# Modulated network of retention, masked attention and feed-forward layers, then hybrid blocks

A Trainium2 kernel in Tile, and a series of changes to it. Each change is traced through the code, then its result is given.

`build` runs `Prog` twice: a recording pass collects the weight plan, and the second pass emits instructions while streaming weights through three `wst` buffers and splitting each non-raw tile into a high and a low part in the four-buffer `wh` and `wl` tags. TensorE multiplies the split parts in three passes per product (`mm3`), and 71 named SBUF slots of 128 by 512 are handed out and returned by `slot` and `free`. In `start`, twelve raw `wms` tiles give the first modulation columns through TensorE, while queued closures in `self.bg` compute the other columns on VectorE from `mst` tiles. `mod_params` then adds the bias and, for scale groups, adds one and multiplies by the norm gain. Tile derives the waits between engines from the order in which the code reads and writes each tile.

## The inputs

The reference program's inputs, by name, type and shape:

~~~text
x: float32 [1, 256, 1024]
c: float32 [1, 1024]
ctx: float32 [1, 256, 1024]
c_ctx: float32 [1024]
w_mod: float32 [2, 1024, 9216]
b_mod: float32 [2, 9216]
norm_g: float32 [2, 3, 1024]
ffn_w_in: float32 [2, 2, 1024, 5632]
ffn_w_out: float32 [2, 2, 2816, 1024]
ret_w_in: float32 [1, 1024, 6144]
ret_w_out: float32 [1, 2048, 1024]
ret_gn_g: float32 [1, 2048]
ret_decay_f: float32 [1, 4]
ret_decay_b: float32 [1, 4]
nat_w_qkv: float32 [1, 1024, 3072]
nat_w_o: float32 [1, 1024, 1024]
nat_rpb: float32 [1, 16, 15, 31]
pool_w: float32 [0, 4, 256, 256]
pool_scale: float32 [0, 1024]
swa_w_qkv: float32 [0, 1024, 1536]
swa_w_o: float32 [0, 1024, 1024]
swa_sink: float32 [0, 16]
final_norm_g: float32 [1024]
positions_2: int32 [1, 256]
rel_bias_2: float32 [32, 8]
norm_mix_pre_2: float32 [2, 1024]
norm_mix_post_2: float32 [2, 1024]
norm_mlp_pre_2: float32 [2, 1024]
norm_mlp_post_2: float32 [2, 1024]
w_in_2: float32 [2, 1024, 6560]
diff_lambda_2: float32 [2, 4, 64]
diff_subln_2: float32 [2, 128]
mla_q_norm_2: float32 [2, 256]
mla_w_uq_2: float32 [2, 256, 768]
mla_kv_norm_2: float32 [2, 128]
mla_w_ukv_2: float32 [2, 128, 1024]
w_branch_2: float32 [2, 3, 512, 1024]
w_out_2: float32 [2, 1024, 1024]
w_up_2: float32 [2, 1024, 4096]
w_down_2: float32 [2, 4096, 1024]
~~~

## The kernel

This version passes the check below. Parts that the changes do not touch are left out, as marked.

~~~python
import math
from contextlib import ExitStack
from functools import partial
from types import SimpleNamespace
import numpy as np
import concourse.bass as bass
from concourse import mybir
F32 = mybir.dt.float32
F32R = mybir.dt.float32r
BF = mybir.dt.bfloat16
I32 = mybir.dt.int32
AF = mybir.ActivationFunctionType
OP = mybir.AluOpType
AX = mybir.AxisListType
D = 1024
NK = 8
FH = 22
EPS = 1e-6
NEG = -1e30
NSLOT = 71
LAM_INIT = [0.8 - 0.6 * math.exp(-0.3 * l) for l in range(2)]
class _Nop:
    def __getattr__(self, name):
        return self
    def __call__(self, *a, **k):
        return self
    def __getitem__(self, i):
        return self
    def __iter__(self):
        return iter(())
NOP = _Nop()
class _Pinned:
    def __init__(self, tc, engine):
        self.tc, self.engine = tc, engine
    def __getattr__(self, name):
        f = getattr(self.engine, name)
        def g(*a, **k):
            return self.tc.keep_in_program_order(f(*a, **k))
        return g
class Pipe:
    def __init__(self):
        self.units = []
        self.pending = []
        self.spacing = 1
        self.credit = 1.0
    def add(self, stages):
        self.units.append(list(stages))
    def tick(self):
        if self.pending and self.credit >= 1 and self.pending[0][1]():
            self.add(self.pending.pop(0)[0])
            self.credit -= 1
        self.credit = min(self.credit + 1.0 / self.spacing, 1.5)
        for u in self.units:
            f = u.pop(0)
            if f:
                f()
        self.units = [u for u in self.units if u]
        return bool(self.units or self.pending)
class Prog:
    def __init__(self, nc, tc, ctx, io, plan):
        self.io = io
        self.tc = tc
        self.rec = plan is None
        self.plan = [] if plan is None else plan
        if self.rec:
            self.nc = self.pinned = NOP
        else:
            self.nc = nc
            self.pinned = SimpleNamespace(vector=_Pinned(tc, nc.vector), scalar=_Pinned(tc, nc.scalar),
                                          tensor=_Pinned(tc, nc.tensor), gpsimd=nc.gpsimd, sync=_Pinned(tc, nc.sync))
            pool = lambda n, b, **k: ctx.enter_context(tc.tile_pool(name=n, bufs=b, **k))
            self.cpool = pool("const", 1)
            self.spool = pool("slots", 1)
            self.wst = pool("wst", 3)
            self.wsp = pool("wsp", 4)
            self.mst = pool("mst", 2)
            self.junkp = pool("junk", 1)
            self.sm = pool("small", 3)
            self.pp = pool("psum", 8, space=bass.MemoryType.PSUM)
            self.dpool = pool("dram", 1, space=bass.MemoryType.DRAM)
        self.free_slots = list(range(NSLOT))
        self.where = {}
        self.nget = self.ndma = self.nsplit = 0
        self.staged = {}
        self.ready = {}
        self.bg = []
        self.tail256 = False
        self.pool_lo = (14, 15)
        self.acc = self.acc_last = None
    def const(self, name, shape, dt=F32):
        if self.rec:
            return NOP
        return self.cpool.tile(shape, dt, name=name)
    def small(self, n, dt=F32):
        if self.rec:
            return NOP
        return self.sm.tile([128, n], dt, name=f"sm{n}")
    def psum(self):
        if self.rec:
            return NOP
        return self.pp.tile([128, 512], F32, name="ps")
    def slot(self, dt=F32):
        if self.rec:
            return NOP
        i = self.free_slots.pop(0)
        t = self.spool.tile([128, 512], dt, name=f"s{i}")
        self.where[id(t)] = (i, t)
        return t
    def rslot(self):
        return self.slot(F32R)
    def free(self, *ts):
        if self.rec:
            return
        for t in ts:
            i, _ = self.where.pop(id(t))
            self.free_slots.append(i)
    STAGE = 3
    SPLIT = 4
    def _dma_to(self, n):
        while self.ndma < min(n, len(self.plan)):
            ap, a, b, _ = self.plan[self.ndma]
            t = self.wst.tile([128, 1024], F32, name="wst")
            v = t[:, :a * b].rearrange("p (a b) -> p a b", a=a)
            self.nc.sync.dma_start(v, ap)
            self.staged[self.ndma] = v
            self.ndma += 1
    def ensure(self, n):
        if self.rec:
            return
        n = min(self.nget + n, len(self.plan))
        while self.nsplit < n:
            i = self.nsplit
            if self.plan[i][3]:
                if i > self.nget:
                    break
                self._dma_to(i + 1)
                self.ready[i] = self.staged.pop(i)
                self.nsplit += 1
                continue
            self._dma_to(i + 1)
            v = self.staged.pop(i)
            a, b = self.plan[i][1:3]
            h = self.wsp.tile([128, 1024], F32R, name="wh")
            l = self.wsp.tile([128, 1024], F32R, name="wl")
            h = h[:, :a * b].rearrange("p (a b) -> p a b", a=a)
            l = l[:, :a * b].rearrange("p (a b) -> p a b", a=a)
            self.nc.scalar.activation(h, v, AF.Copy)
            (self.nc.gpsimd if i in self.pool_lo else self.nc.vector).tensor_sub(l, v, h.bitcast(F32))
            self.ready[i] = (h, l)
            self.nsplit += 1
            self._dma_to(self.nsplit + self.STAGE)
    def get(self, ap, a, b, raw=False, ahead=2):
        if self.rec:
            self.plan.append((ap, a, b, raw))
            return (NOP, NOP)
        assert self.plan[self.nget][1:] == (a, b, raw), (self.nget, a, b)
        self.ensure(1 if raw else 1 + ahead)
        r = self.ready.pop(self.nget)
        self.nget += 1
        if self.bg and not raw and ahead:
            self.bg.pop(0)()
        return r
    def drain_bg(self):
        while self.bg:
            self.bg.pop(0)()
    def mm3(self, out, w, x, start, stop):
        mm = self.nc.tensor.matmul
        mm(out, w[0], x[0], start=start, stop=False)
        mm(out, w[0], x[1], start=False, stop=False)
        mm(out, w[1], x[0], start=False, stop=stop)
    def gemm(self, out, w, xs, k0=0, nk=None, first=True, last=True):
        nk = nk or len(xs)
        for i in range(nk):
            self.mm3(out, (w[0][:, i], w[1][:, i]), xs[k0 + i],
                     first and i == 0, last and i == nk - 1)
    def lead(self, src, halves, mm):
        for i, hv in enumerate(halves):
            src.stats(hv)
            src.bcast(hv)
            for k in range(NK):
                src.make(k, hv)
                if i + 1 < len(halves):
                    if k == 3:
                        src.stats(halves[i + 1])
# ... lines 185 to 188 left out
    def group(self, chunks, halves, src):
        accs = [self.psum() for _ in chunks]
        def mm(k, hv):
            _, a, b = hv
            hi, lo = src.x[k]
            for p, w in zip(accs, chunks):
                self.mm3(p[:, a:b], (w[0][:, k], w[1][:, k]), (hi[:, a:b], lo[:, a:b]), k == 0, k == NK - 1)
        self.lead(src, halves, mm)
        return src.x, accs
    def tail(self, halves, steps, src):
# ... lines 199 to 201 left out
        for i, f in enumerate(s):
            f()
            if i == (0 if len(s) == 3 else 1):
                src.stats(halves[0])
            if i == (1 if len(s) == 3 else 2):
                src.bcast(halves[0])
                src.make(0, halves[0])
                src.make(1, halves[0])
    def split(self, hi, lo, src, scale=None):
        nc = self.nc
        if scale is None:
            nc.scalar.activation(hi, src, AF.Copy)
            nc.vector.tensor_sub(lo, src, hi.bitcast(F32))
        else:
            nc.scalar.activation(hi, src, AF.Copy, scale=scale)
            nc.vector.scalar_tensor_tensor(lo, src, scale, hi.bitcast(F32), op0=OP.mult, op1=OP.subtract)
    def st_add(self, src, a, b, last=False):
        nc = self.nc
        if self.acc is None:
            self.acc = self.slot()
            nc.scalar.activation(self.acc[:, a:b], src, AF.Square)
        else:
            sq = self.slot()
            nc.scalar.activation(sq[:, a:b], src, AF.Square)
            if last:
                self.acc_last = sq
            else:
                nc.vector.tensor_add(self.acc[:, a:b], self.acc[:, a:b], sq[:, a:b])
                self.free(sq)
    def pow_rstd(self, out, src, n, inv):
        self.nc.vector.tensor_scalar(out, src, inv, EPS, op0=OP.mult, op1=OP.add)
        self.nc.gpsimd.tensor_tensor(out, out, self.mhalf[:, :n], op=OP.pow)
    def st_rstd(self, a, b, last=True):
        nt = (b - a) // 128
        r = self.small(4)
        def sums(x):
            ps = self.psum()
            for t in range(nt):
                self.nc.tensor.matmul(ps[:, t:t + 1], x[:, a + t * 128:a + (t + 1) * 128], self.ones[:, :1],
                                      start=True, stop=True)
            return ps[:, :nt]
        if self.acc_last is None:
# ... lines 244 to 250 left out
        if last:
            self.free(*[x for x in (self.acc, self.acc_last) if x is not None])
            self.acc = self.acc_last = None
        return r
    def bcast(self, r, nt):
        rb = self.psum()
        for t in range(nt):
            self.nc.tensor.matmul(rb[:, t * 128:(t + 1) * 128], r[:, t:t + 1].to_broadcast([128, 128]),
                                  self.ident, start=True, stop=True)
        return rb
    def ada(self, l, j, halves):
        prog, nc = self, self.nc
        T = halves[-1][2]
        class Src:
            def __init__(self):
                self.x = [None] * NK
                self.r, self.rb, self.done = {}, {}, set()
                self.tiles = []
            def stats(self, hv):
                v, a, b = hv
                if v not in self.r:
                    self.r[v] = prog.st_rstd(a, b, b == T)
            def bcast(self, hv):
                v, a, b = hv
                if v not in self.rb:
                    self.rb[v] = prog.bcast(self.r[v], (b - a) // 128)
            def make(self, k, hv):
# ... lines 278 to 281 left out
                if self.x[k] is None:
                    self.x[k] = prog.rslot(), prog.rslot()
                    self.tiles.extend(self.x[k])
                    self.x[k] = tuple(t[:, :T] for t in self.x[k])
                hi, lo = self.x[k]
                u = prog.slot()
                gs, sh = prog.mp(l, j, 1, k, v), prog.mp(l, j, 0, k, v)
                nc.vector.scalar_tensor_tensor(u[:, a:b], prog.h[k][:, a:b], gs, self.rb[v][:, :b - a],
                                               op0=OP.mult, op1=OP.mult)
                nc.scalar.activation(hi[:, a:b], u[:, a:b], AF.Identity, bias=sh)
                nc.vector.scalar_tensor_tensor(lo[:, a:b], u[:, a:b], sh, hi.bitcast(F32)[:, a:b],
                                               op0=OP.add, op1=OP.subtract)
                prog.free(u)
        return Src()
    def mp(self, l, j, kind, k, v):
        return self.P[l][:, 3 * j + kind, k, v:v + 1]
    def mod_tiles(self, l, group):
        j = group // 3
        nv = 2 if l == 0 or group in (0, 1, 2, 3, 4) else 1
        out = [(l, group, k, nv) for k in range(NK)]
        return out
    def queue_mod(self, groups, skip=0, params=True):
        if self.rec:
            return
        tiles = [x for l, g in groups for x in self.mod_tiles(l, g)][skip:]
        state = {"next": 0, "st": {}}
        def dma(n):
            while state["next"] < min(n, len(tiles)):
                l, g, k, nv = tiles[state["next"]]
                t = self.mst.tile([128, 1024], F32, name="mst")
                self.pinned.sync.dma_start(t, self.io["wm"][l, g * NK + k])
                state["st"][state["next"]] = t
                state["next"] += 1
        def one(i):
            def f():
                dma(i + 2)
                l, g, k, nv = tiles[i]
                t = state["st"].pop(i)
                for v in range(nv):
                    junk = self.junkp.tile([128, 1024], BF, name="junk")
                    self.pinned.vector.scalar_tensor_tensor(
                        junk, t, 1.0, self.sb[:, v], op0=OP.mult, op1=OP.mult,
                        accum_out=self.P[l][:, g, k, v:v + 1])
                if params and k == NK - 1:
                    self.mod_params(l, g, nv)
            return f
        self.bg += [one(i) for i in range(len(tiles))]
    def mod_params(self, l, g, nv):
        nc = self.nc
        p = self.P[l][:, g, :, :nv]
        nc.vector.tensor_add(p, p, self.bm[:, l, g, :].unsqueeze(2).to_broadcast([128, NK, nv]))
        j, kind = divmod(g, 3)
        if kind == 1:
            nc.vector.scalar_tensor_tensor(p, p, 1.0, self.ng[:, l, j, :].unsqueeze(2).to_broadcast([128, NK, nv]),
                                           op0=OP.add, op1=OP.mult)
        elif kind == 2 and j != 1:
            nc.vector.tensor_scalar(p, p, 0.5, None, op0=OP.mult)
    def ffn(self, l, f, j, halves, src, nxt, hook=None):
        nc, io = self.nc, self.io
        T = halves[-1][2]
        G = []
        def evac(a, b):
            s = self.slot()
            nc.scalar.activation(s[:, :T], a[:, :T], AF.Silu)
            nc.vector.tensor_mul(s[:, :T], s[:, :T], b[:, :T])
# ... lines 347 to 362 left out
        for m in range(2, FH):
# ... lines 364 to 369 left out
            evac(*ab)
            if T == 256 and m in hook:
                hook[m]()
        self.free(*src.tiles)
        parts = ((0, 8), (8, 8), (16, 6))
        for m in range(NK - 1 if T == 512 else NK):
# ... lines 376 to 379 left out
            if m == NK - 1:
                self.ensure(3)
            self.residual(l, j, m, p, halves, True)
            if m == 1 and hook and T == 512:
                hook()
            if m >= 1 and T == 256:
                src = src2 = nxt() if m == 1 else src2
                for k in range(m + 1):
                    src.make(k)
        if T == 512:
# ... lines 390 to 392 left out
            def steps(hv):
                _, a, b = hv
                g = [(t[0][:, a:b], t[1][:, a:b]) for t in G]
                def step(w, k0, n):
                    def fn():
                        self.gemm(p[:, a:b], w, g, k0, n, k0 == 0, k0 == 16)
                        if k0 == 16:
                            self.residual(l, j, m, p, [hv], True)
                    return fn
                return [step(w, k0, n) for w, (k0, n) in zip(ws, parts)]
            src = nxt()
            self.tail(halves, steps, src)
            self.ensure(1)
        if T == 512:
            self.free(*[t for g in G for t in g])
# ... lines 408 to 410 left out
    def residual(self, l, j, m, p, halves, stats):
        for v, a, b in halves:
            self.nc.vector.scalar_tensor_tensor(self.h[m][:, a:b], p[:, a:b], self.mp(l, j, 2, m, v),
                                                self.h[m][:, a:b], op0=OP.mult, op1=OP.add)
        if stats:
            a, b = halves[0][1], halves[-1][2]
            self.st_add(self.h[m][:, a:b], a, b, m == NK - 1 and b - a == 256 and self.tail256)
    def ret_tables(self):
        nc, io = self.pinned, self.io
        d, z, s, t = (self.small(8) for _ in range(4)) if not self.rec else (NOP,) * 4
        lg = self.const("lg", [128, 8])
        w = [self.const(f"lgw{i}", [128, 8]) for i in range(5)]
# ... lines 423 to 444 left out
        for h in range(4):
            f, b = slice(h, h + 1), slice(4 + h, 5 + h)
            row = []
            for jt in range(2):
                x = dif[:, jt * 256:jt * 256 + 256]
# ... lines 450 to 456 left out
                self.free(u)
                row.append(tab)
            tabs.append(row)
        self.free(dif)
        self.tabs = tabs
    def ret(self, l, j, src, nxt):
        nc, io = self.nc, self.io
        HV = [(0, 0, 256), (1, 256, 512)]
        tabs = self.tabs
        cs = self.slot()
        nc.sync.dma_start(cs.rearrange("p (a b) -> p a b", a=2), io["rope"])
        gn = self.const("gn", [128, 16])
        nc.sync.dma_start(gn, io["gn"])
        cos, sin = cs[:, :256], cs[:, 256:]
        H = [dict() for _ in range(4)]
# ... lines 472 to 489 left out
        def qk(h):
# ... lines 491 to 494 left out
            else:
                ps = []
                for i in range(2):
# ... lines 498 to 501 left out
                    if i == 0:
                        H[h]["q"] = rope(ps[0], ps[1], 1.0)
            if "q" not in H[h]:
                H[h]["q"] = rope(ps[0], ps[1], 1.0)
            H[h]["k"] = rope(ps[2], ps[3], 1.0 / 16)
        def tokmajor(i, h):
            ps = [self.psum() for _ in range(4)]
            for c in range(4):
                w = self.get(io["rvg"][i, h, :, 2 * c:2 * c + 2], 2, 512)
                for n in range(2):
                    k = 2 * c + n
                    for t in range(4):
                        x = xs[k] if not self.rec else (NOP, NOP)
                        ts = slice(t * 128, t * 128 + 128)
                        self.mm3(ps[t], (x[0][:, ts], x[1][:, ts]), (w[0][:, n], w[1][:, n]), k == 0, k == NK - 1)
            return ps
        def v(h):
            H[h]["v"] = []
            for p in tokmajor(0, h):
                hi, lo = self.rslot(), self.rslot()
                self.split(hi, lo, p)
                H[h]["v"].append((hi, lo))
        def g(h):
            H[h]["g"] = []
            for p in tokmajor(1, h):
                t = self.slot()
                nc.scalar.activation(t, p, AF.Silu)
                H[h]["g"].append(t)
        def scores(h):
            H[h]["a"] = []
            for jt in range(4):
# ... lines 533 to 535 left out
                for d in range(2):
                    kk, qq = H[h]["k"][d], H[h]["q"][d]
                    self.mm3(p[:, :n], (kk[0][:, js], kk[1][:, js]), (qq[0][:, :n], qq[1][:, :n]), d == 0, d == 1)
                tab = tabs[h][jt % 2] if not self.rec else NOP
                s, hi, lo = self.slot(), self.rslot(), self.rslot()
                nc.vector.tensor_mul(s[:, :n], p[:, :n], tab[:, 256:] if jt < 2 else tab)
# ... lines 542 to 546 left out
        def o(h):
# ... lines 548 to 551 left out
            for it in range(4):
                p = self.psum()
                jts = range(4) if it < 2 else (2, 3)
                for n, jt in enumerate(jts):
                    A, V = H[h]["a"][jt], H[h]["v"][jt]
                    i = slice(it * 128, it * 128 + 128)
                    self.mm3(p, (A[0][:, i], A[1][:, i]), V, n == 0, n == len(jts) - 1)
                nc.vector.bn_stats(st[:, it], p)
                nc.vector.bn_aggr(mv[:, it], st[:, it])
# ... lines 561 to 583 left out
            def part(w, m, hv, stats):
                a, b = hv[0][1], hv[-1][2]
                n = m % 2
                p = self.psum()
                self.gemm(p[:, a:b], (w[0][:, 4 * n:4 * n + 4], w[1][:, 4 * n:4 * n + 4]),
                          [(t[0][:, a:b], t[1][:, a:b]) for t in H[h]["yT"]])
                self.residual(l, j, m, p, hv, stats)
# ... lines 591 to 618 left out
    def nat(self, l, j, src, nxt):
        nc, io = self.nc, self.io
        LC = [(0, 0, 256), (1, 256, 512)]
# ... lines 622 to 625 left out
        V = [[] for _ in range(4)]
        def vout(n, ps):
            for t in range(4):
                hi, lo = self.rslot(), self.rslot()
                self.split(hi, lo, ps[t])
                V[t].append((hi, lo))
        def vmm(ps, t, k, w, i):
            ts = slice(t * 128, t * 128 + 128)
            self.mm3(ps[t], (xs[k][0][:, ts], xs[k][1][:, ts]), (w[0][:, i], w[1][:, i]), k == 0, k == NK - 1)
        ps = [self.psum() for _ in range(4)]
        ws = [self.get(io["nv"][0, :, 2 * c:2 * c + 2], 2, 512, ahead=0) for c in range(4)]
        def mm(k, hv):
            for t in (0, 1) if hv[0] == 0 else (2, 3):
                vmm(ps, t, k, ws[k // 2], k % 2)
# ... lines 640 to 650 left out
        def proj_k(p):
            w = self.get(io["nqk"][1, p], NK, 128)
            a = self.psum()
            self.gemm(a, w, xs)
            hi, lo = self.rslot(), self.rslot()
            self.split(hi, lo, a)
            Kt[p] = (hi, lo)
        def proj_q(p):
            w = self.get(io["nqk"][0, p], NK, 128)
            a = self.psum()
            self.gemm(a[:, :256], w, [(x[0][:, :256], x[1][:, :256]) for x in xs])
            Q[p] = [self.rslot(), self.rslot()]
            for i, t in enumerate(Q[p]):
                r, z = slice(64 * i, 64 * i + 64), slice(64 - 64 * i, 128 - 64 * i)
                nc.gpsimd.memset(t.bitcast(F32)[z], 0.0)
                self.split(t[r, :256], t[r, 256:], a[r, :256], 0.125)
# ... lines 667 to 736 left out
        def wo(k):
            for a, w in zip(acc, ws):
                self.mm3(a[:, :256], (w[0][:, k], w[1][:, k]), (O[k][:, :256], O[k][:, 256:]), k == 0, k == NK - 1)
# ... lines 740 to 753 left out
        L = [(0, 0, 256)]
# ... lines 755 to 765 left out
    def prep2(self):
# ... lines 767 to 775 left out
        rv = self.dpool.tile([8, 384], F32, name="rv") if not self.rec else NOP
# ... lines 777 to 804 left out
        MAGIC = 12582912.0
# ... lines 806 to 858 left out
    def pair(self):
        t = self.rslot()
        self.pairs.append(t)
        return t[:, :256], t[:, 256:]
# ... lines 863 to 869 left out
            def stats(self, hv):
                pass
            bcast = stats
            def make(self, k, hv):
                hsrc(k)
                g = prog.n2[:, l, n, k:k + 1]
                hi, lo = self.x[k] = prog.pair()
                h = prog.h[k][:, :256]
                nc.scalar.activation(hi, h, AF.Copy, scale=g)
                nc.vector.scalar_tensor_tensor(lo, h, g, hi.bitcast(F32), op0=OP.mult, op1=OP.subtract)
                prog.st_add(h, 0, 256)
            def rstd(self):
                return prog.st_rstd(0, 256)
            def settle(self):
                pass
# ... lines 885 to 891 left out
            def stats(self, hv):
                pass
# ... lines 894 to 923 left out
            def settle(self):
                rb = prog.bcast(self.r1, 2)
                for k in range(NK):
                    h = prog.h[k][:, :256]
                    nc.vector.scalar_tensor_tensor(h, h, prog.fg[:, k:k + 1], rb[:, :256], op0=OP.mult, op1=OP.mult)
        return Src()
    def rms_rows(self, r):
        rb = self.bcast(r, 2)
        t = self.slot()
        self.nc.scalar.activation(t[:, :256], rb[:, :256], AF.Copy)
        return t
    def post(self, l, n, Y):
        nc = self.nc
        r = self.st_rstd(0, 256)
        rb = self.bcast(r, 2)
        def src(k):
            y = Y[k // 2][:, 256 * (k % 2):256 * (k % 2) + 256] if not self.rec else NOP
            nc.vector.scalar_tensor_tensor(y, y, self.n2[:, l, n, k:k + 1], rb[:, :256], op0=OP.mult, op1=OP.mult)
            nc.vector.tensor_add(self.h[k][:, :256], self.h[k][:, :256], y)
            if k == NK - 1:
                self.free(*Y)
        return src
    def block2(self, l, src):
# ... lines 947 to 952 left out
        QK = {}
        def fm(m):
            w = self.get(io["w2"][l, m], NK, 128)
            p = self.psum()
            self.gemm(p[:, :256], w, xs)
            return p
        def scaled(p, s):
            nc.vector.tensor_mul(s[:, :256], p[:, :256], rb[:, :256])
        def qk(name, m):
            qk_out(name, fm(m))
# ... lines 963 to 1074 left out
        BR = {}
# ... lines 1076 to 1101 left out
        def scores(q, k):
            p = self.psum()
            for qt in range(2):
                a = qt * 128
                self.mm3(p[:, qt * 256:qt * 256 + 256], (q[:, a:a + 128], q[:, 256 + a:384 + a]),
                         (k[:, :256], k[:, 256:]), True, True)
            return p
        def pv(out, v, c, t):
            for kt in range(2):
                vv = v[kt] if not self.rec else (NOP, NOP)
                q = slice(256 * kt, 256 * kt + 256)
                self.mm3(out, (vv[0][:, c], vv[1][:, c]), (t[0][:, q], t[1][:, q]), kt == 0, kt == 1)
        def diff(h):
            u = {}
            def S():
# ... lines 1117 to 1121 left out
                (s1, m1), (s2, m2) = o
                if self.rec:
                    q = []
                nc.vector.tensor_scalar(m2[:, 6:8], m2[:, 4:6], self.neglam[:, l:l + 1], None, op0=OP.mult)
# ... lines 1126 to 1131 left out
            def T():
                u["t"] = transposed(u["s"])
                self.free(u["s"])
            def V():
                p = self.psum()
                pv(p[:, :256], QK["dv"], slice(h * 128, h * 128 + 128), u["t"])
                self.free(*u["t"])
                o, sq = self.slot(), self.slot()
                nc.scalar.activation(o[:, :256], p[:, :256], AF.Copy)
                nc.scalar.activation(sq[:, :256], p[:, :256], AF.Square)
                u["o"], u["sq"] = o, sq
            def N():
                p = self.psum()
                for t in range(2):
                    nc.tensor.matmul(p[:, t:t + 1], u["sq"][:, 128 * t:128 * t + 128], self.ones[:, :1],
                                     start=True, stop=True)
                u["r"] = self.small(4)
                self.pow_rstd(u["r"][:, :2], p[:, :2], 2, 1.0 / 128)
                self.free(u["sq"])
# ... lines 1151 to 1160 left out
        def norm_p(s, sm):
            for i, (a, b) in enumerate(((0, 128), (128, 384))):
                nc.vector.tensor_scalar(s[:, a:b], s[:, a:b], sm[:, 4 + i:5 + i], None, op0=OP.mult)
        def moba(h):
            u = {}
            def S():
                q, k = QK[f"bq{h}"], QK[f"bk{h}"]
                p = scores(q, k)
                s, sm = softmax(p, self.bias[4 + h], 128 ** -0.5, 1.0)
                norm_p(s, sm)
                self.free(q, k)
                u["s"] = s
            def T():
                u["t"] = transposed(u["s"])
                self.free(u["s"])
            def V():
                p = self.psum()
                pv(p[:, :256], QK["bv"], slice(h * 128, h * 128 + 128), u["t"])
                self.free(*u["t"])
                t = self.rslot()
                self.split(t[:, :256], t[:, 256:], p[:, :256])
                BR[1, h] = t
# ... lines 1183 to 1186 left out
            def S():
                q, k = QK[f"mq{h}"], QK[f"mk{h}"]
                p = scores(q, k)
                s, sm = softmax(p, self.bias[8 + h], 1.0, 96 ** -0.5)
                norm_p(s, sm)
                self.free(q, k)
                u["s"] = s
            def T():
                u["t"] = transposed(u["s"])
                self.free(u["s"])
# ... lines 1197 to 1209 left out
        GT = []
        def gate(i):
            p = fm(20 + i)
            s = self.slot() if i % 2 == 0 else GT[-1]
            if i % 2 == 0:
                GT.append(s)
            o = s[:, 256 * (i % 2):256 * (i % 2) + 256] if not self.rec else NOP
            nc.vector.tensor_mul(o, p[:, :256], rb[:, :256])
            nc.scalar.activation(o, o, AF.Tanh, scale=0.5)
        pipe = Pipe()
        def do(f, *args):
            f(*args)
            pipe.tick()
# ... lines 1223 to 1230 left out
        units += [(mla, h, "mv", f"mk{h}") for h in range(8)] + [(moba, h, "bv", f"bk{h}") for h in range(4)]
        pipe.pending = [(f(h), (lambda a=a, b=b: a in QK and b in QK)) for f, h, a, b in units]
        pipe.spacing = 2.5
        tok("dv", 0, pipe.tick)
# ... lines 1235 to 1250 left out
        M = []
        for mp in range(4):
# ... lines 1253 to 1260 left out
            for b in range(3):
                g = GT[b * 4 + mp] if not self.rec else NOP
                nc.vector.scalar_tensor_tensor(g, g, 1.0, ps[b], op0=OP.add, op1=OP.mult)
            g = [GT[b * 4 + mp] if not self.rec else NOP for b in range(3)]
            nc.vector.tensor_add(g[0], g[0], g[1])
            nc.vector.tensor_add(g[0], g[0], g[2])
# ... lines 1267 to 1273 left out
        Y = self.outs(io["wo2"][l], [(0, 8)], M)
        self.free(*[x for mp in range(4) for x in QK[f"m{mp}"]])
        return self.xplain(l, 2, self.post(l, 1, Y))
    def outs(self, W, parts, X):
        nc = self.nc
        Y = []
        for m in range(NK):
            p = self.psum()
            for i, (k0, n) in enumerate(parts):
                w = self.get(W[m, :, k0:k0 + n], n, 128)
                self.gemm(p[:, :256], w, X, k0, n, i == 0, i == len(parts) - 1)
            if m == NK - 1:
                self.ensure(3)
            if m % 2 == 0:
                Y.append(self.slot())
            y = Y[-1][:, 256 * (m % 2):256 * (m % 2) + 256]
            nc.scalar.activation(y, p[:, :256], AF.Copy)
            self.st_add(p[:, :256], 0, 256, m == NK - 1)
        return Y
    def mlp2(self, l, src):
# ... lines 1294 to 1314 left out
                for a in acc:
                    evac(a)
            evac(p)
        self.free(*xt, rb)
        Y = self.outs(io["wdn"][l], [(k, 8) for k in (0, 8, 16, 24)], U)
        self.free(*ut)
        return self.xplain(l + 1, 0, self.post(l, 3, Y))
    def start(self):
        nc, io = self.nc, self.io
        c = self.const
        cr = [self.slot() for _ in range(4)]
        for i in range(4):
            nc.sync.dma_start(cr[i][:1, :], io["cb"][:, i // 2, 512 * (i % 2):512 * (i % 2) + 512])
        sp = c("sp", [128, NK, 2])
        nc.sync.dma_start(sp, io["cp"])
        self.ident = c("ident", [128, 128])
        self.ones = c("ones", [128, 2])
        self.mhalf = c("mhalf", [128, 8])
        nc.vector.memset(self.ones, 1.0)
        nc.vector.memset(self.mhalf, -0.5)
        self.h = [self.slot() for _ in range(NK)]
        nc.scalar.activation(sp, sp, AF.Silu)
        self.sb = c("sb", [128, 2, 1024])
        for v in range(2):
            for i in range(2):
                ps = self.psum()
                nc.tensor.matmul(ps, self.ones[:1, :1].to_broadcast([1, 128]), cr[2 * v + i][:1, :],
                                 start=True, stop=True)
                nc.scalar.activation(self.sb[:, v, 512 * i:512 * i + 512], ps, AF.Silu)
        self.free(*cr)
        self.P = [c(f"P{l}", [128, 9, NK, 2]) for l in range(2)]
        self.queue_mod([(0, 1)], 4, False)
        row = [self.slot() for _ in range(3)]
        pt = self.psum()
        for n in range(3):
            ps = self.psum()
            for q in range(4):
                w = self.get(io["wms"][n, :, 2 * q:2 * q + 2], 2, 512, raw=True)
                for i in range(2):
                    k = 2 * q + i
                    nc.tensor.matmul(ps[:2, :], sp[:, k], w[:, i], start=k == 0, stop=k == NK - 1) \
                        if not self.rec else None
                if (4 * n + q) % 3 == 1 and self.bg:
                    self.bg.pop(0)()
                if n == 0 and q == 1:
                    nc.gpsimd.dma_start(self.ident, io["ident"])
                    self.ng = c("ng", [128, 2, 3, NK])
                    nc.gpsimd.dma_start(self.ng, io["ng"])
                    self.bm = c("bm", [128, 2, 9, NK])
                    nc.gpsimd.dma_start(self.bm, io["bm"])
                if 4 * n + q < NK:
                    nc.sync.dma_start(self.h[4 * n + q], io["hx"][:, 4 * n + q])
                if n == 2:
                    for k in (2 * q, 2 * q + 1):
                        self.st_add(self.h[k], 0, 512)
            nc.scalar.activation(row[n][:2, :], ps[:2, :], AF.Copy)
            for k in range(4):
                o = 8 * n + 2 * k
                nc.tensor.matmul(pt[:, o:o + 2], row[n][:2, k * 128:(k + 1) * 128], self.ident[:2, :2],
                                 start=True, stop=True)
        nc.vector.tensor_copy(self.P[0][:, 0].rearrange("p a b -> p (a b)"), pt[:, :16])
        nc.vector.tensor_copy(self.P[0][:, 1, :4].rearrange("p a b -> p (a b)"), pt[:, 16:24])
        self.mod_params(0, 0, 2)
        self.mod_params(0, 1, 2)
        self.free(*row)
    def run(self, stop=None):
        nc, io = self.nc, self.io
        LC = [(0, 0, 256), (1, 256, 512)]
        L = [(0, 0, 256)]
        self.start()
        self.queue_mod([(0, g) for g in (2, 3, 4, 5, 6, 7, 8)])
        ada = lambda l, j, hv: (lambda: self.ada(l, j, hv))
        src = ada(0, 0, LC)()
        src = self.ffn(0, 0, 0, LC, src, ada(0, 1, LC), self.ret_tables)
        if stop == "ffn0":
            return self.dump()
        self.drain_bg()
        self.queue_mod([(1, g) for g in (0, 1, 2, 3, 4, 5, 6, 7, 8)])
        src = self.ret(0, 1, src, ada(0, 2, LC))
        if stop == "ret":
            return self.dump()
        src = self.ffn(0, 1, 2, LC, src, ada(1, 0, LC))
        if stop == "ffn1":
            return self.dump()
        src = self.ffn(1, 0, 0, LC, src, ada(1, 1, LC))
        if stop == "ffn2":
            return self.dump()
        self.drain_bg()
        self.tail256 = True
        src = self.nat(1, 1, src, ada(1, 2, L))
        if stop == "nat":
            return self.dump()
        src = self.ffn(1, 1, 2, L, src, self.first_src, {4: self.prep2, 16: self.prep2_bias})
        if stop == "ffn3":
            return self.dump()
        nl = 1 if stop == "s0" else 2
        for l in range(nl):
            src = self.mlp2(l, self.block2(l, src))
        for k in range(NK):
            src.h(k)
            nc.sync.dma_start(io["out"][:, k], self.h[k][:, :256])
    def dump(self):
        self.drain_bg()
        if not self.rec:
            for k in range(NK):
                self.nc.sync.dma_start(self.io["out"][:, k], self.h[k])
def layout(inputs):
    f = lambda a: np.ascontiguousarray(a)
    g = {k: np.asarray(v) for k, v in inputs.items()}
    o = {}
    h = np.concatenate([g["x"][0], g["ctx"][0]], 0)
    o["hx"] = f(h.T.reshape(NK, 128, 512).transpose(1, 0, 2))
    c2 = np.stack([g["c"][0], g["c_ctx"]])
    o["cb"] = f(c2[None])
    o["cp"] = f(c2.reshape(2, NK, 128).transpose(2, 1, 0))
    o["anti"] = np.ascontiguousarray(np.eye(128, dtype=np.float32)[::-1])
    o["ident"] = np.eye(128, dtype=np.float32)
    o["ng"] = f(g["norm_g"].reshape(2, 3, NK, 128).transpose(3, 0, 1, 2))
    o["bm"] = f(g["b_mod"].reshape(2, 9, NK, 128).transpose(3, 0, 1, 2))
    wm = g["w_mod"]
    o["wms"] = f(wm[0][:, :1536].reshape(NK, 128, 3, 512).transpose(2, 1, 0, 3))
    o["wm"] = f(wm.transpose(0, 2, 1).reshape(2, 72, 128, 1024))
    col = lambda w, nk: w.reshape(w.shape[:-2] + (nk, 128, w.shape[-1] // 128, 128))
    tiles = lambda w, nk: f(np.moveaxis(col(w, nk), (-4, -3, -2, -1), (-2, -3, -4, -1)))
    o["win"] = tiles(g["ffn_w_in"], NK)
    o["wout"] = tiles(g["ffn_w_out"], FH)
    w = tiles(g["ret_w_in"][0][:, :2048], NK)
    o["rqk"] = w.reshape(2, 8, 128, NK, 128)
    w = g["ret_w_in"][0][:, 2048:].reshape(NK, 128, 2, 4, 512)
    o["rvg"] = f(w.transpose(2, 3, 1, 0, 4))
    w = g["ret_w_out"][0].reshape(4, 4, 128, 4, 2, 128)
    o["rwo"] = f(w.transpose(0, 3, 2, 4, 1, 5).reshape(4, 4, 128, 8, 128))
    o["gn"] = f(g["ret_gn_g"][0].reshape(16, 128).T)
    o["dec"] = f(np.concatenate([g["ret_decay_f"][0], g["ret_decay_b"][0]])[None])
    i = np.arange(256, dtype=np.float32)
    o["dif"] = f((i[None, :] - i[:, None]).reshape(2, 128, 256).transpose(1, 0, 2))
    inv = np.float32(10000.0) ** (-np.arange(0, 256, 2, dtype=np.float32) / np.float32(256))
    ang = (inv[:, None] * i[None, :]).astype(np.float32).astype(np.float64)
    o["rope"] = f(np.stack([np.cos(ang), np.sin(ang)], 1).astype(np.float32))
    w = g["nat_w_qkv"][0]
    o["nqk"] = tiles(w[:, :2048], NK).reshape(2, 8, 128, NK, 128)
    o["nv"] = f(w[:, 2048:].reshape(NK, 128, 2, 512).transpose(2, 1, 0, 3))
    o["nwo"] = tiles(g["nat_w_o"][0], NK)
    c0 = np.clip(np.arange(64) - 8, 0, 48)
    cc = np.arange(64)
# ... lines 1460 to 1464 left out
    b = np.where(inw[None, None, :, None, :], b, np.float32(0))
    o["rpb"] = f(b.reshape(16, 128, 384))
    o["natmask"] = f(np.concatenate([m, m], 0))
    o["relb"] = g["rel_bias_2"]
# ... lines 1469 to 1476 left out
    o["tri"] = f(np.where(k > 128 + q, NEG, 0.0).astype(np.float32))
    o["pos"] = f(g["positions_2"]).astype(np.int32, copy=False).reshape(1, 256)
    iv = (10000.0 ** (-np.arange(16, dtype=np.float32) * np.float32(2.0) / np.float32(32))).astype(np.float32)
    rc = np.zeros((128, 4), np.float32)
    rc[64:, 0] = np.tile(iv, 4)
# ... lines 1482 to 1485 left out
    o["ropecol"] = rc
    o["lam"] = f(g["diff_lambda_2"].reshape(1, 512))
    cv = lambda a: a.reshape(2, NK, 128).transpose(2, 0, 1)
    o["n2"] = f(np.stack([cv(g[n + "_2"]) for n in
                          ("norm_mix_pre", "norm_mix_post", "norm_mlp_pre", "norm_mlp_post")], 2))
    o["fg"] = f(g["final_norm_g"].reshape(NK, 128).T)
    o["sv"] = f(np.concatenate([g["diff_subln_2"][None], g["mla_q_norm_2"].reshape(2, 2, 128).transpose(1, 0, 2),
                                g["mla_kv_norm_2"][None]], 0).transpose(2, 1, 0))
    m = np.arange(128)
# ... lines 1495 to 1499 left out
    fm = np.concatenate([w[..., 3072:3456], kt, w[..., 0:1024], w[..., 1536:2560], w[..., 3488:]], -1)
    o["w2"] = tiles(fm, NK)
    v = np.stack([w[..., 1024:1536], w[..., 2560:3072]], 1)
    o["w2v"] = f(v.reshape(2, 2, NK, 128, 512).transpose(0, 1, 3, 2, 4))
    uq = g["mla_w_uq_2"].reshape(2, 256, 8, 96)
    uq = np.concatenate([uq, uq[..., 80:96], uq[..., 64:80]], -1)
    o["uq"] = f(uq.reshape(2, 2, 128, 8, 128).transpose(0, 2, 3, 1, 4).reshape(2, 128, 16, 128))
    kv = g["mla_w_ukv_2"].reshape(2, 128, 8, 128)
    o["ukn"] = f(np.concatenate([kv[..., :64], np.zeros_like(kv[..., 64:])], -1))
    o["ukv"] = f(kv[..., 64:].reshape(2, 128, 1, 512))
    w = g["w_branch_2"].reshape(2, 3, 4, 128, 4, 2, 128)
    o["wbr"] = f(w.transpose(0, 1, 4, 3, 5, 2, 6).reshape(2, 3, 4, 128, 8, 128))
    o["wo2"] = tiles(g["w_out_2"], NK)
    o["wup"] = tiles(g["w_up_2"], NK)
    o["wdn"] = tiles(g["w_down_2"], 32)
    return o
def build(nc, tc, ctx, io, stop=None):
    p = Prog(nc, tc, ctx, io, None)
    p.run(stop)
    q = Prog(nc, tc, ctx, io, p.plan)
    q.run(stop)
def kernel(**inputs):
    import concourse.bacc as bacc
    import concourse.tile as tile
    from concourse.bass_utils import run_bass_kernel_spmd
    nc = bacc.Bacc("TRN2", target_bir_lowering=False, num_devices=1)
    arrays, io = {}, {}
    for name, a in layout(inputs).items():
        arrays["in_" + name] = a
        io[name] = nc.dram_tensor("in_" + name, a.shape, mybir.dt.from_np(a.dtype), kind="ExternalInput").ap()
    io["out"] = nc.dram_tensor("out_0", (128, NK, 256), F32, kind="ExternalOutput").ap()
# ... lines 1531 to 1533 left out
    got = np.asarray(r.results[0]["out_0"])
    return np.ascontiguousarray(got.transpose(2, 1, 0).reshape(1, 256, 1024))
~~~

## The check

Each version is built for the chip and then run in the instruction-level simulator with its race detector on. The run must end, and the outputs must be finite and agree with the reference within bounds. A version can fail by a data race (a PSUM bank conflict among them), a semaphore race, a deadlock, NaN or inf, wrong values, a read of memory that it has not written, or a refusal by the build. The simulator fills memory that was never written with NaN and refuses most reads of bytes that still belong to an earlier tile. Tile gives a tile its slot at its first write; tiles of one tag take their slots in the order in which the code first writes them, while other ready work may be reordered; a deadlock over slots is found when the kernel is built.

## Change 1, to the kernel above

~~~diff
--- before.py
+++ after.py
@@ -1333,6 +1333,8 @@
         nc.vector.memset(self.ones, 1.0)
         nc.vector.memset(self.mhalf, -0.5)
         self.h = [self.slot() for _ in range(NK)]
+        for k in range(NK):
+            nc.sync.dma_start(self.h[k], io["hx"][:, k])
         nc.scalar.activation(sp, sp, AF.Silu)
         self.sb = c("sb", [128, 2, 1024])
         for v in range(2):
@@ -1362,10 +1364,8 @@
                     nc.gpsimd.dma_start(self.ng, io["ng"])
                     self.bm = c("bm", [128, 2, 9, NK])
                     nc.gpsimd.dma_start(self.bm, io["bm"])
-                if 4 * n + q < NK:
-                    nc.sync.dma_start(self.h[4 * n + q], io["hx"][:, 4 * n + q])
-                if n == 2:
-                    for k in (2 * q, 2 * q + 1):
+                if n == 1 and q == 0:
+                    for k in range(NK):
                         self.st_add(self.h[k], 0, 512)
             nc.scalar.activation(row[n][:2, :], ps[:2, :], AF.Copy)
             for k in range(4):
~~~

All eight input loads into `self.h` move to just after the slots are taken, and all eight `st_add` calls move to the single point `n == 1 and q == 0`. Two things are to be checked: whether each `self.h[k]` is still loaded exactly once before `st_add` reads it, and whether the slots `st_add` takes for `acc` and `sq` at that point are distinct from the live `row` slots.

The added loop issues `nc.sync.dma_start(self.h[k], io["hx"][:, k])` for k from 0 to 7. The deleted lines under `if 4 * n + q < NK:` held the only other such load in `start`, so each slot is loaded once. `cr` took indices 0 to 3 and `self.h` took 4 to 11, each the first tile of its tag, so no load waits for an earlier holder. The `st_add` calls are traced at trip 4 of 12, after all eight loads, and read columns 0 to 512, which is the whole tile loaded. Tile makes each `AF.Square` activation wait for its load to complete.

`self.free(*cr)` appends 0 to 3 at the end of `free_slots`, so `row` pops 12, 13 and 14. The first `st_add` pops 15 for `acc` and writes all 512 columns. The next seven pop 16 to 22 for `sq`, and each goes back to the end of the list. None equals 12, 13 or 14, which stay out until `self.free(*row)`. Eight squares are summed, each once, so the sum of squares is complete.

Verdict: it passes the check.

Result: the version passed the check.

## Change 2, to the kernel above

~~~diff
--- before.py
+++ after.py
@@ -1375,7 +1375,7 @@
         nc.vector.tensor_copy(self.P[0][:, 0].rearrange("p a b -> p (a b)"), pt[:, :16])
         nc.vector.tensor_copy(self.P[0][:, 1, :4].rearrange("p a b -> p (a b)"), pt[:, 16:24])
         self.mod_params(0, 0, 2)
-        self.mod_params(0, 1, 2)
+        self.drain_bg()
         self.free(*row)
     def run(self, stop=None):
         nc, io = self.nc, self.io
~~~

At the end of `start`, the explicit call `self.mod_params(0, 1, 2)` is replaced by `self.drain_bg()`. Two things are to be checked: whether the closures queued by `self.queue_mod([(0, 1)], 4, False)` have all run before `P[0]` is used, and whether `mod_params` is still applied exactly once to group 1 of `P[0]`.

`self.queue_mod([(0, 1)], 4, False)` skips k 0 to 3 and queues four closures, for k 4 to 7. The `wms` loop makes 12 trips and pops one closure where `(4 * n + q) % 3 == 1`, at trips 1, 4, 7 and 10. All four have run when the loop ends, so columns 4 to 7 of group 1 hold their products. The two `tensor_copy` calls fill group 0 and columns 0 to 3 of group 1. `P[0]` is fully written for both groups.

Inside a closure `mod_params` stands behind `if params and k == NK - 1:`, and `params` is False here, so none of the four calls it. `self.drain_bg()` then meets an empty list and emits nothing. The later `queue_mod` in `run` covers groups 2 to 8 of layer 0. Group 1 thus gets `mod_params` zero times: the bias `bm`, the added 1.0 and the factor `ng` are all missing. `make` reads these columns as `gs` and scales every normalised input of the first feed-forward layer by them, so the outputs are wrong.

Verdict: it gives wrong values.

Result: the version gave wrong values.

~~~text
output 0 (1, 256, 1024): relative error 1.323e+00 (under 2e-2 is asked for); farthest at (0, 151, 225): 4.376979827880859 for -11.376452445983887
~~~

## Change 3, to the kernel above

~~~diff
--- before.py
+++ after.py
@@ -67,7 +67,7 @@
         else:
             self.nc = nc
             self.pinned = SimpleNamespace(vector=_Pinned(tc, nc.vector), scalar=_Pinned(tc, nc.scalar),
-                                          tensor=_Pinned(tc, nc.tensor), gpsimd=nc.gpsimd, sync=_Pinned(tc, nc.sync))
+                                          tensor=_Pinned(tc, nc.tensor), gpsimd=nc.gpsimd, sync=nc.sync)
             pool = lambda n, b, **k: ctx.enter_context(tc.tile_pool(name=n, bufs=b, **k))
             self.cpool = pool("const", 1)
             self.spool = pool("slots", 1)
@@ -300,7 +300,7 @@
         nv = 2 if l == 0 or group in (0, 1, 2, 3, 4) else 1
         out = [(l, group, k, nv) for k in range(NK)]
         return out
-    def queue_mod(self, groups, skip=0, params=True):
+    def queue_mod(self, groups, skip=0):
         if self.rec:
             return
         tiles = [x for l, g in groups for x in self.mod_tiles(l, g)][skip:]
@@ -309,7 +309,7 @@
             while state["next"] < min(n, len(tiles)):
                 l, g, k, nv = tiles[state["next"]]
                 t = self.mst.tile([128, 1024], F32, name="mst")
-                self.pinned.sync.dma_start(t, self.io["wm"][l, g * NK + k])
+                self.nc.sync.dma_start(t, self.io["wm"][l, g * NK + k])
                 state["st"][state["next"]] = t
                 state["next"] += 1
         def one(i):
@@ -322,7 +322,7 @@
                     self.pinned.vector.scalar_tensor_tensor(
                         junk, t, 1.0, self.sb[:, v], op0=OP.mult, op1=OP.mult,
                         accum_out=self.P[l][:, g, k, v:v + 1])
-                if params and k == NK - 1:
+                if k == NK - 1:
                     self.mod_params(l, g, nv)
             return f
         self.bg += [one(i) for i in range(len(tiles))]
@@ -1333,6 +1333,8 @@
         nc.vector.memset(self.ones, 1.0)
         nc.vector.memset(self.mhalf, -0.5)
         self.h = [self.slot() for _ in range(NK)]
+        for k in range(NK):
+            nc.sync.dma_start(self.h[k], io["hx"][:, k])
         nc.scalar.activation(sp, sp, AF.Silu)
         self.sb = c("sb", [128, 2, 1024])
         for v in range(2):
@@ -1343,7 +1345,7 @@
                 nc.scalar.activation(self.sb[:, v, 512 * i:512 * i + 512], ps, AF.Silu)
         self.free(*cr)
         self.P = [c(f"P{l}", [128, 9, NK, 2]) for l in range(2)]
-        self.queue_mod([(0, 1)], 4, False)
+        self.queue_mod([(0, 1)], 4)
         row = [self.slot() for _ in range(3)]
         pt = self.psum()
         for n in range(3):
@@ -1354,7 +1356,7 @@
                     k = 2 * q + i
                     nc.tensor.matmul(ps[:2, :], sp[:, k], w[:, i], start=k == 0, stop=k == NK - 1) \
                         if not self.rec else None
-                if (4 * n + q) % 3 == 1 and self.bg:
+                if (4 * n + q) % 3 == 2 and len(self.bg) > 1:
                     self.bg.pop(0)()
                 if n == 0 and q == 1:
                     nc.gpsimd.dma_start(self.ident, io["ident"])
@@ -1375,7 +1377,7 @@
         nc.vector.tensor_copy(self.P[0][:, 0].rearrange("p a b -> p (a b)"), pt[:, :16])
         nc.vector.tensor_copy(self.P[0][:, 1, :4].rearrange("p a b -> p (a b)"), pt[:, 16:24])
         self.mod_params(0, 0, 2)
-        self.mod_params(0, 1, 2)
+        self.drain_bg()
         self.free(*row)
     def run(self, stop=None):
         nc, io = self.nc, self.io
~~~

The `mst` loads leave the pinned sync wrapper, `self.h` gains an early load beside the existing one, and group 1's `mod_params` moves into its last queued closure, run by `drain_bg`. Two things are to be checked: whether that closure runs only after `P[0][:, 1, :4]` is copied from `pt`, and whether both loads of each `self.h[k]` are ordered before `st_add` reads it.

`self.queue_mod([(0, 1)], 4)` queues four closures, k 4 to 7. The pop needs `(4 * n + q) % 3 == 2 and len(self.bg) > 1`: trips 2, 5 and 8 see lengths 4, 3 and 2 and pop, and trip 11 sees length 1 and does not. Every `get` in this loop is raw, so it pops nothing either. The k = 7 closure therefore runs in `self.drain_bg()`, traced after both `tensor_copy` calls. Its `mod_params` reads columns 0 to 3 from the copy and 4 to 7 from `accum_out`, with `bm` and `ng` loaded at trip 1. The direct call is gone, so group 1 is adjusted once.

Each `self.h[k]` is loaded before the loop and again at trip k, from the same `io["hx"][:, k]`. `st_add` reads it on trips 8 to 11. The Trainium skill's page "DMA: Bandwidth & Descriptors" says that a shared queue does not order two DMAs and a completion wait does. Tile places that wait for the repeated write and again for the read. Using plain `nc.sync` removes only scheduling order; the waits on `mst` buffers remain.

Verdict: it passes the check.

Result: the version passed the check.

## Change 4, on top of change 3

~~~diff
--- before.py
+++ after.py
@@ -85,7 +85,6 @@
         self.ready = {}
         self.bg = []
         self.tail256 = False
-        self.pool_lo = (14, 15)
         self.acc = self.acc_last = None
     def const(self, name, shape, dt=F32):
         if self.rec:
@@ -145,7 +144,7 @@
             h = h[:, :a * b].rearrange("p (a b) -> p a b", a=a)
             l = l[:, :a * b].rearrange("p (a b) -> p a b", a=a)
             self.nc.scalar.activation(h, v, AF.Copy)
-            (self.nc.gpsimd if i in self.pool_lo else self.nc.vector).tensor_sub(l, v, h.bitcast(F32))
+            self.nc.vector.tensor_sub(l, v, h.bitcast(F32))
             self.ready[i] = (h, l)
             self.nsplit += 1
             self._dma_to(self.nsplit + self.STAGE)
@@ -300,10 +299,10 @@
         nv = 2 if l == 0 or group in (0, 1, 2, 3, 4) else 1
         out = [(l, group, k, nv) for k in range(NK)]
         return out
-    def queue_mod(self, groups, skip=0):
+    def queue_mod(self, groups):
         if self.rec:
             return
-        tiles = [x for l, g in groups for x in self.mod_tiles(l, g)][skip:]
+        tiles = [x for l, g in groups for x in self.mod_tiles(l, g)]
         state = {"next": 0, "st": {}}
         def dma(n):
             while state["next"] < min(n, len(tiles)):
@@ -1345,10 +1344,9 @@
                 nc.scalar.activation(self.sb[:, v, 512 * i:512 * i + 512], ps, AF.Silu)
         self.free(*cr)
         self.P = [c(f"P{l}", [128, 9, NK, 2]) for l in range(2)]
-        self.queue_mod([(0, 1)], 4)
-        row = [self.slot() for _ in range(3)]
-        pt = self.psum()
-        for n in range(3):
+        self.queue_mod([(0, 1)])
+        row = [self.slot(), self.slot()]
+        for n in range(2):
             ps = self.psum()
             for q in range(4):
                 w = self.get(io["wms"][n, :, 2 * q:2 * q + 2], 2, 512, raw=True)
@@ -1356,28 +1354,27 @@
                     k = 2 * q + i
                     nc.tensor.matmul(ps[:2, :], sp[:, k], w[:, i], start=k == 0, stop=k == NK - 1) \
                         if not self.rec else None
-                if (4 * n + q) % 3 == 2 and len(self.bg) > 1:
-                    self.bg.pop(0)()
+                if n or q:
+                    if self.bg:
+                        self.bg.pop(0)()
                 if n == 0 and q == 1:
                     nc.gpsimd.dma_start(self.ident, io["ident"])
                     self.ng = c("ng", [128, 2, 3, NK])
                     nc.gpsimd.dma_start(self.ng, io["ng"])
                     self.bm = c("bm", [128, 2, 9, NK])
                     nc.gpsimd.dma_start(self.bm, io["bm"])
-                if 4 * n + q < NK:
-                    nc.sync.dma_start(self.h[4 * n + q], io["hx"][:, 4 * n + q])
-                if n == 2:
-                    for k in (2 * q, 2 * q + 1):
-                        self.st_add(self.h[k], 0, 512)
             nc.scalar.activation(row[n][:2, :], ps[:2, :], AF.Copy)
-            for k in range(4):
-                o = 8 * n + 2 * k
-                nc.tensor.matmul(pt[:, o:o + 2], row[n][:2, k * 128:(k + 1) * 128], self.ident[:2, :2],
-                                 start=True, stop=True)
+        if not self.rec:
+            self._dma_to(9)
+        self.drain_bg()
+        for k in range(NK):
+            self.st_add(self.h[k], 0, 512)
+        pt = self.psum()
+        for k in range(NK):
+            nc.tensor.matmul(pt[:, 2 * k:2 * k + 2], row[k // 4][:2, (k % 4) * 128:(k % 4 + 1) * 128],
+                             self.ident[:2, :2], start=True, stop=True)
         nc.vector.tensor_copy(self.P[0][:, 0].rearrange("p a b -> p (a b)"), pt[:, :16])
-        nc.vector.tensor_copy(self.P[0][:, 1, :4].rearrange("p a b -> p (a b)"), pt[:, 16:24])
         self.mod_params(0, 0, 2)
-        self.drain_bg()
         self.free(*row)
     def run(self, stop=None):
         nc, io = self.nc, self.io
@@ -1434,7 +1431,7 @@
     o["ng"] = f(g["norm_g"].reshape(2, 3, NK, 128).transpose(3, 0, 1, 2))
     o["bm"] = f(g["b_mod"].reshape(2, 9, NK, 128).transpose(3, 0, 1, 2))
     wm = g["w_mod"]
-    o["wms"] = f(wm[0][:, :1536].reshape(NK, 128, 3, 512).transpose(2, 1, 0, 3))
+    o["wms"] = f(wm[0][:, :1024].reshape(NK, 128, 2, 512).transpose(2, 1, 0, 3))
     o["wm"] = f(wm.transpose(0, 2, 1).reshape(2, 72, 128, 1024))
     col = lambda w, nk: w.reshape(w.shape[:-2] + (nk, 128, w.shape[-1] // 128, 128))
     tiles = lambda w, nk: f(np.moveaxis(col(w, nk), (-4, -3, -2, -1), (-2, -3, -4, -1)))
~~~

Group 1's modulation moves wholly to queued `mst` tiles, the third `wms` chunk and the later `self.h` loads go, and `pool_lo` is dropped. Two things are to be checked: whether all eight `accum_out` columns of group 1 are written before its `mod_params`, and whether `self._dma_to(9)` takes a `wst` buffer whose earlier tile can be released.

`self.queue_mod([(0, 1)])` queues eight closures, k 0 to 7, each with two `scalar_tensor_tensor` calls since `nv` is 2. The loop has 8 trips, and `if n or q:` pops on trips 1 to 7, so closures 0 to 6 run there. `self.drain_bg()` runs closure 7, which writes its two columns and then calls `mod_params(0, 1, 2)`. All 16 columns are written earlier in the code, and `bm` and `ng` are loaded at trip 1. Group 0 gets its 16 columns from `pt[:, :16]`, filled from both `row` tiles.

Each raw `get` calls `_dma_to(i + 1)`, so `ndma` is 8 after the loop. `self._dma_to(9)` adds one load, plan index 8. With three `wst` buffers it takes the buffer of index 5, whose two matmuls were traced at `n` 1, `q` 1 and depend on nothing later. The buffer is released, and `ensure` later finds index 8 in `staged`.

The early loop still loads all eight `self.h[k]` ahead of `st_add`, and the splits now use VectorE, with the same operands.

Verdict: it passes the check.

Result: the version passed the check.

## Change 5, on top of change 4

~~~diff
--- before.py
+++ after.py
@@ -67,7 +67,7 @@
         else:
             self.nc = nc
             self.pinned = SimpleNamespace(vector=_Pinned(tc, nc.vector), scalar=_Pinned(tc, nc.scalar),
-                                          tensor=_Pinned(tc, nc.tensor), gpsimd=nc.gpsimd, sync=nc.sync)
+                                          tensor=_Pinned(tc, nc.tensor), gpsimd=nc.gpsimd, sync=_Pinned(tc, nc.sync))
             pool = lambda n, b, **k: ctx.enter_context(tc.tile_pool(name=n, bufs=b, **k))
             self.cpool = pool("const", 1)
             self.spool = pool("slots", 1)
@@ -85,6 +85,7 @@
         self.ready = {}
         self.bg = []
         self.tail256 = False
+        self.pool_lo = (14, 15)
         self.acc = self.acc_last = None
     def const(self, name, shape, dt=F32):
         if self.rec:
@@ -299,16 +300,16 @@
         nv = 2 if l == 0 or group in (0, 1, 2, 3, 4) else 1
         out = [(l, group, k, nv) for k in range(NK)]
         return out
-    def queue_mod(self, groups):
+    def queue_mod(self, groups, skip=0, params=True):
         if self.rec:
             return
-        tiles = [x for l, g in groups for x in self.mod_tiles(l, g)]
+        tiles = [x for l, g in groups for x in self.mod_tiles(l, g)][skip:]
         state = {"next": 0, "st": {}}
         def dma(n):
             while state["next"] < min(n, len(tiles)):
                 l, g, k, nv = tiles[state["next"]]
                 t = self.mst.tile([128, 1024], F32, name="mst")
-                self.nc.sync.dma_start(t, self.io["wm"][l, g * NK + k])
+                self.pinned.sync.dma_start(t, self.io["wm"][l, g * NK + k])
                 state["st"][state["next"]] = t
                 state["next"] += 1
         def one(i):
@@ -321,7 +322,7 @@
                     self.pinned.vector.scalar_tensor_tensor(
                         junk, t, 1.0, self.sb[:, v], op0=OP.mult, op1=OP.mult,
                         accum_out=self.P[l][:, g, k, v:v + 1])
-                if k == NK - 1:
+                if params and k == NK - 1:
                     self.mod_params(l, g, nv)
             return f
         self.bg += [one(i) for i in range(len(tiles))]
@@ -1354,9 +1355,8 @@
                     k = 2 * q + i
                     nc.tensor.matmul(ps[:2, :], sp[:, k], w[:, i], start=k == 0, stop=k == NK - 1) \
                         if not self.rec else None
-                if n or q:
-                    if self.bg:
-                        self.bg.pop(0)()
+                if (4 * n + q) % 3 == 1 and self.bg:
+                    self.bg.pop(0)()
                 if n == 0 and q == 1:
                     nc.gpsimd.dma_start(self.ident, io["ident"])
                     self.ng = c("ng", [128, 2, 3, NK])
~~~

The pinned sync wrapper returns for the `mst` loads, `pool_lo`, `skip` and `params` reappear, and background closures are popped less often in the `wms` loop. Two things are to be checked: whether the pinned `mst` loads can each obtain one of two buffers without a cyclic wait, and whether `drain_bg` runs every remaining closure before group 1's parameters are needed.

Closures leave `self.bg` by `pop(0)`, so they run in order. Closure 0 loads `mst` tiles 0 and 1, and closure i, for i from 1 to 6, loads tile i + 1 through `dma(i + 2)`. With two buffers, tile j takes the buffer of tile j - 2. That tile's two readers belong to closure j - 2, while tile j is loaded at the head of closure j - 1, so every slot wait points to instructions earlier in the code. Program order on the pinned queue runs the same way and closes no circle. `self._dma_to(9)` falls between closures 2 and 3 and needs the `wst` buffer of plan index 5, whose matmuls are also earlier.

`queue_mod([(0, 1)])` uses `skip=0` and `params=True`, so eight closures exist and `if params and k == NK - 1:` holds in the last. Trips 1, 4 and 7 of the 8 pop closures 0 to 2. `self.drain_bg()` runs closures 3 to 7, and closure 7 calls `mod_params(0, 1, 2)` with all 16 columns written. `ada(0, 0, LC)` is built in `run` only after `start` returns, so group 1 is complete before its use.

Verdict: it passes the check.

Result: the version passed the check.

## Change 6, on top of change 3

~~~diff
--- before.py
+++ after.py
@@ -300,7 +300,7 @@
         nv = 2 if l == 0 or group in (0, 1, 2, 3, 4) else 1
         out = [(l, group, k, nv) for k in range(NK)]
         return out
-    def queue_mod(self, groups, skip=0):
+    def queue_mod(self, groups, skip=0, params=True):
         if self.rec:
             return
         tiles = [x for l, g in groups for x in self.mod_tiles(l, g)][skip:]
@@ -1364,10 +1364,8 @@
                     nc.gpsimd.dma_start(self.ng, io["ng"])
                     self.bm = c("bm", [128, 2, 9, NK])
                     nc.gpsimd.dma_start(self.bm, io["bm"])
-                if 4 * n + q < NK:
-                    nc.sync.dma_start(self.h[4 * n + q], io["hx"][:, 4 * n + q])
-                if n == 2:
-                    for k in (2 * q, 2 * q + 1):
+                if n == 1 and q == 0:
+                    for k in range(NK):
                         self.st_add(self.h[k], 0, 512)
             nc.scalar.activation(row[n][:2, :], ps[:2, :], AF.Copy)
             for k in range(4):
~~~

The second load of each `self.h[k]` is removed, all eight `st_add` calls move to `n == 1 and q == 0`, and `queue_mod` gains a `params` argument. Two things are to be checked: whether the remaining early loads write every `self.h[k]` before `st_add` reads it, and whether group 1's `mod_params` still runs once, after `P[0][:, 1, :4]` is written.

The loop ahead of `nc.scalar.activation(sp, sp, AF.Silu)` still loads `self.h[0]` to `self.h[7]`, slots 4 to 11, each 512 columns wide. The removed loads repeated the same source. `st_add` now runs for all eight k at trip 4 of 12, traced after every load, and Tile makes each `AF.Square` wait for its DMA. `row` holds indices 12 to 14, `acc` takes 15 and the seven `sq` tiles take 16 to 22, so no square lands on a live slot. Each of the eight squares enters the sum once.

The closure in `one` tests `if k == NK - 1:`, and `params` is not part of that test, so the new argument changes no branch. Four closures, k 4 to 7, are queued. Trips 2, 5 and 8 pop three, and at trip 11 `len(self.bg) > 1` is false with one left. That closure, k = 7, runs in `self.drain_bg()` after the `tensor_copy` into `P[0][:, 1, :4]`. Its `mod_params(0, 1, 2)` finds columns 0 to 7 written and is the only call for group 1.

Verdict: it passes the check.

Result: the version passed the check.

## Change 7, to the kernel above

~~~diff
--- before.py
+++ after.py
@@ -309,7 +309,7 @@
             while state["next"] < min(n, len(tiles)):
                 l, g, k, nv = tiles[state["next"]]
                 t = self.mst.tile([128, 1024], F32, name="mst")
-                self.pinned.sync.dma_start(t, self.io["wm"][l, g * NK + k])
+                self.nc.sync.dma_start(t, self.io["wm"][l, g * NK + k])
                 state["st"][state["next"]] = t
                 state["next"] += 1
         def one(i):
@@ -322,7 +322,7 @@
                     self.pinned.vector.scalar_tensor_tensor(
                         junk, t, 1.0, self.sb[:, v], op0=OP.mult, op1=OP.mult,
                         accum_out=self.P[l][:, g, k, v:v + 1])
-                if params and k == NK - 1:
+                if k == NK - 1:
                     self.mod_params(l, g, nv)
             return f
         self.bg += [one(i) for i in range(len(tiles))]
~~~

The `mst` loads are issued on plain `nc.sync`, and the queued closure for `k == NK - 1` now calls `mod_params` regardless of `params`. Two things are to be checked: whether the `mst` buffers are still reused only after their readers finish, and whether `mod_params` acts on group 1 of `P[0]` exactly once and after `P[0][:, 1, :4]` is written.

Four `mst` tiles share two buffers. Tile 2 is loaded by closure 1 and takes the buffer of tile 0, whose two readers were traced in closure 0; tile 3 follows tile 1 likewise. Tile records these waits on plain `nc.sync` as well, so the buffers are safe.

The closures cover k 4 to 7 and are popped at trips 1, 4, 7 and 10. The one for k = 7 runs at `n` 2, `q` 2 and now calls `mod_params(0, 1, 2)` there. Its first instruction, `nc.vector.tensor_add(p, p, ...)`, reads all eight k of `P[0][:, 1]`. Columns 4 to 7 are written, but columns 0 to 3 come from `pt[:, 16:24]`, which is copied only after the loop. The read meets bytes of `P[0]` that were never written, and the version stops there.

On a chip the later copy would replace columns 0 to 3. A second fault would remain: the direct `self.mod_params(0, 1, 2)` would adjust columns 4 to 7 a second time. It stands later in the code, so the unwritten read is met first.

Verdict: it reads memory that it has not written, or goes out of bounds.

Result: the version read memory that it had not written, or went out of bounds.

~~~text
RuntimeError: Attempt to read data for sbuf tensor P0_118 (id: 23) accessed memory that's partially uninitialized
~~~

## Change 8, on top of change 6

~~~diff
--- before.py
+++ after.py
@@ -300,7 +300,7 @@
         nv = 2 if l == 0 or group in (0, 1, 2, 3, 4) else 1
         out = [(l, group, k, nv) for k in range(NK)]
         return out
-    def queue_mod(self, groups, skip=0, params=True):
+    def queue_mod(self, groups, skip=0):
         if self.rec:
             return
         tiles = [x for l, g in groups for x in self.mod_tiles(l, g)][skip:]
@@ -1356,7 +1356,7 @@
                     k = 2 * q + i
                     nc.tensor.matmul(ps[:2, :], sp[:, k], w[:, i], start=k == 0, stop=k == NK - 1) \
                         if not self.rec else None
-                if (4 * n + q) % 3 == 2 and len(self.bg) > 1:
+                if (4 * n + q) % 3 == 2 and self.bg:
                     self.bg.pop(0)()
                 if n == 0 and q == 1:
                     nc.gpsimd.dma_start(self.ident, io["ident"])
@@ -1372,6 +1372,7 @@
                 o = 8 * n + 2 * k
                 nc.tensor.matmul(pt[:, o:o + 2], row[n][:2, k * 128:(k + 1) * 128], self.ident[:2, :2],
                                  start=True, stop=True)
+        self.ensure(4)
         nc.vector.tensor_copy(self.P[0][:, 0].rearrange("p a b -> p (a b)"), pt[:, :16])
         nc.vector.tensor_copy(self.P[0][:, 1, :4].rearrange("p a b -> p (a b)"), pt[:, 16:24])
         self.mod_params(0, 0, 2)
~~~

The pop condition in the `wms` loop becomes `self.bg` in place of `len(self.bg) > 1`, `self.ensure(4)` is added after the loop, and `params` is removed. Two things are to be checked: whether the four weight splits fit the `wh` and `wl` buffers, and whether the closure that calls `mod_params` for group 1 runs after `P[0][:, 1, :4]` is written.

The loop consumes twelve raw plan entries, so `self.ensure(4)` splits indices 12 to 15. That needs four `wh` and four `wl` tiles, and pool `wsp` has four buffers per tag. After split i, `_dma_to(self.nsplit + self.STAGE)` loads up to index i + 3, which takes the `wst` buffer of index i, whose activation and `tensor_sub` are already traced. The splits fit.

Four closures, k 4 to 7, are queued. With the test reduced to `self.bg`, trips 2, 5, 8 and 11 pop all four. The k = 7 closure runs at `n` 2, `q` 3 and calls `mod_params(0, 1, 2)`, whose `tensor_add` reads every column of `P[0][:, 1]`. Columns 0 to 3 are still unwritten: the matmuls into `pt[:, 16:24]` and the `tensor_copy` follow that trip. The read of `P[0]` meets memory that nothing has written.

A chip would be harmed too. The later `tensor_copy` puts raw products into columns 0 to 3, and `self.drain_bg()` finds an empty list, so they never receive bias and gain. That shows only afterwards, in the values.

Verdict: it reads memory that it has not written, or goes out of bounds.

Result: the version read memory that it had not written, or went out of bounds.

~~~text
RuntimeError: Attempt to read data for sbuf tensor P0_126 (id: 23) accessed memory that's partially uninitialized
~~~

## Change 9, on top of change 6

~~~diff
--- before.py
+++ after.py
@@ -300,7 +300,7 @@
         nv = 2 if l == 0 or group in (0, 1, 2, 3, 4) else 1
         out = [(l, group, k, nv) for k in range(NK)]
         return out
-    def queue_mod(self, groups, skip=0, params=True):
+    def queue_mod(self, groups, skip=0):
         if self.rec:
             return
         tiles = [x for l, g in groups for x in self.mod_tiles(l, g)][skip:]
@@ -1372,6 +1372,7 @@
                 o = 8 * n + 2 * k
                 nc.tensor.matmul(pt[:, o:o + 2], row[n][:2, k * 128:(k + 1) * 128], self.ident[:2, :2],
                                  start=True, stop=True)
+        self.ensure(4)
         nc.vector.tensor_copy(self.P[0][:, 0].rearrange("p a b -> p (a b)"), pt[:, :16])
         nc.vector.tensor_copy(self.P[0][:, 1, :4].rearrange("p a b -> p (a b)"), pt[:, 16:24])
         self.mod_params(0, 0, 2)
~~~

A call `self.ensure(4)` is added after the `wms` loop in `start`, so four weight tiles are split early, and `params` is removed from `queue_mod`. Two things are to be checked: whether four split pairs plus the loads staged behind them fit the `wh`, `wl` and `wst` buffers without a cyclic wait, and whether `ready` still hands later `get` calls their tiles in plan order.

Twelve raw gets leave `nget` and `nsplit` at 12, and raw tiles take no `wsp` buffer, so all four `wh` and all four `wl` buffers are free. `self.ensure(4)` sets n to 16 and splits indices 12 to 15, exactly four pairs. After split i, `_dma_to` reaches index i + 3, which takes the `wst` buffer of index i out of three; the activation and `tensor_sub` reading it are already traced. After split 15, indices 16 to 18 stay staged in the three buffers. Every wait points to earlier code, so no circle closes.

`ready` is keyed by plan index and `get` takes its entry from it through `self.ready.pop(self.nget)`, so tiles 12 to 15 come out in plan order. `nsplit` is 16, so the first later `ensure` that asks for more continues at 16, and every later split takes its buffers in the same plan order as before.

`ensure` pops no closure. One remains after trips 2, 5 and 8, and `self.drain_bg()` runs it after both `tensor_copy` calls, so `mod_params` reads a fully written group 1.

Verdict: it passes the check.

Result: the version passed the check.
